# A change to a kernel

A Trainium2 kernel in raw Bass. Each change is traced through the code before it is run; then its result is given, and at the end why.

## The inputs

From the reference program:

~~~python
D_MODEL = 2048
BATCH = 1
SEQ = 256
DEPTH = 1
HEAD_DIM = 128
SB_HEADS = D_MODEL // (2 * HEAD_DIM)
GDN_HEADS = D_MODEL // (2 * HEAD_DIM)
SB_WIDTH = SB_HEADS * HEAD_DIM
GDN_WIDTH = GDN_HEADS * HEAD_DIM
D_MIX = SB_WIDTH + GDN_WIDTH
N_IN = 3 * SB_WIDTH + 4 * GDN_WIDTH + 2 * GDN_HEADS
SB_BLOCK = 128
SHORT_CONV = 4
CHUNK = 64
N_MEM = 256
X_HEADS = 4
X_HEAD_DIM = 128
X_WIDTH = X_HEADS * X_HEAD_DIM
D_FF = (11 * D_MODEL) // 4
FFN_CONV = 3
EPS = 1e-6
DEPTH_2 = 2
N_MIXERS = 2
BLOCK = 128
NEG_INF = -1e30
RMS_EPS = 1e-6
FOX_HEAD_DIM = 64
FOX_HEADS = D_MODEL // FOX_HEAD_DIM
FOX_WIDTH = FOX_HEADS * FOX_HEAD_DIM
FOX_IN = 4 * FOX_WIDTH + FOX_HEADS
SWA_HEAD_DIM = 64
SWA_Q_HEADS = D_MODEL // SWA_HEAD_DIM
SWA_KV_HEADS = SWA_Q_HEADS // 8
SWA_GROUP = SWA_Q_HEADS // SWA_KV_HEADS
SWA_WINDOW = 128
SWA_WIDTH = SWA_Q_HEADS * SWA_HEAD_DIM
SWA_KV_WIDTH = SWA_KV_HEADS * SWA_HEAD_DIM
SWA_IN = 2 * SWA_WIDTH + 2 * SWA_KV_WIDTH
ROPE_THETA = 500000.0
def setup_inputs(seed=0):
    out = dict(first_inputs(seed))
    for name, value in second_inputs(seed + 1).items():
        if name != "x":
            out[name + "_2"] = value
    return out
def setup_inputs(seed=0):
    import zlib
    import numpy as np
    out = dict(_drawn_inputs(seed))
    spreads = {}
    factors = {'mix_norm': 3.374,
     'gdn_norm': 6.485,
     'xattn_norm': 8.0,
     'mem_norm': 8.0,
     'ffn_norm': 3.947,
     'ffn_conv_bias': 4.081,
     'final_norm': 2.728,
     'norm_g_2': 6.32,
     'swa_sinks_2': 42.507,
     'final_g_2': 7.514}
    for name, (base, spread) in spreads.items():
        noise = np.random.default_rng([zlib.crc32(name.encode()), seed]).standard_normal(out[name].shape)
        drawn = base * np.exp(spread * noise) if base else spread * noise
        out[name] = __import__('jax').numpy.asarray(drawn.astype(out[name].dtype))
    for name, factor in factors.items():
        out[name] = (out[name] * factor).astype(out[name].dtype)
    return out
~~~

## The kernel

This version passes the check below. Parts that the changes do not touch are left out, as marked.

~~~python
from contextlib import ExitStack
import numpy as np
import concourse.bass as bass
from concourse import mybir
F = mybir.dt.float32
R = mybir.dt.float32r
ALU = mybir.AluOpType
ACTF = mybir.ActivationFunctionType
AX = mybir.AxisListType.X
T = 256
EPS = 1e-6
NRAW, NW, HI_AHEAD, LO_AHEAD, RAHEAD = 5, 6, 5, 4, 4
# ... lines 13 to 31 stand in the diff
    rot = np.zeros((128, 128), np.float32)
    for base in (0, 64):
        for a in range(8):
            rot[base + 8 + a, base + a] = -1.0
            rot[base + a, base + 8 + a] = 1.0
    c["rot"] = rot
    freq = (np.float32(500000.0) ** (-np.arange(8, dtype=np.float32) / np.float32(8))).astype(np.float32)
    ang = (np.arange(T, dtype=np.float32)[:, None] * freq[None, :]).astype(np.float32)
    cos, sin = np.cos(ang).T, np.sin(ang).T
    C = np.ones((128, T), np.float32)
    S = np.zeros((128, T), np.float32)
# ... lines 43 to 49 stand in the diff
P_FCONV = P_GCONV + 24 * 4
# ... lines 51 to 57 left out
def chunk_plan():
    out = [(f"g{x}0", 16) for x in "qkv"] + [("ba", 4)] + [(f"g{x}1", 16) for x in "qkv"]
# ... lines 60 to 85 left out
def weight_stream(w_in, w_out, w_xq, w_xkv, w_xo, w_up, w_down, fox_in, fox_out, swa_in, swa_out):
    def col(w, c0, n=512, r0=0, rows=None):
        return (w, c0, n, r0, rows or w.shape[0])
    src = {"xk": col(w_xkv, 0), "xv": col(w_xkv, 512), "ba": col(w_in, 7168, 16), "xq": col(w_xq, 0),
# ... lines 90 to 112 left out
    at = 0
    for key, k in plan:
        w, c0, n, r0, rows = src[key]
# ... lines 116 to 129 left out
        self.engine, self.seen = engine, {}
    def wait_ge(self, sem, value):
        if self.seen.get(sem.name, 0) < value:
            self.seen[sem.name] = value
            self.engine.wait_ge(sem, value)
def ticks(n):
    for _ in range(n):
        yield
# ... lines 138 to 165 left out
T_NORM = {0: 7, 1: END["wo3"] + 4, 2: END["xo3"] + 6, 4: END["fo3"] + 4}
# ... lines 167 to 175 stand in the diff
T_WO = [[ENDS[f"wo{n}", p] + 1 for p in range(2)] for n in range(4)]
# ... lines 177 to 196 left out
def program(nc, xT, memT, ws, par, cst, cscr, out):
    with ExitStack() as ctx:
        sem = lambda n: ctx.enter_context(nc.semaphore(n))
# ... lines 200 to 210 left out
        conv_ac, conv_ve, conv_done = (sem(n) for n in ("conv_ac", "conv_ve", "conv_done"))
        ba_pe, ba_ve, ba_ac = (sem(n) for n in ("ba_pe", "ba_ve", "ba_ac"))
        l2_sq, l2_sum, l2_rs, l2_ve = (sem(n) for n in ("l2_sq", "l2_sum", "l2_rs", "l2_ve"))
        qd_pe, qd_ve, qd_ac, qd_po = (sem(n) for n in ("qd_pe", "qd_ve", "qd_ac", "qd_po"))
        rc_pe, rc_ve, rc_ac, rc_st = (sems(n, 2) for n in ("rc_pe", "rc_ve", "rc_ac", "rc_st"))
# ... lines 216 to 228 left out
        slots = [ctx.enter_context(nc.psum_tensor(f"main{i}", [128, 2, 512], F)) for i in range(2)]
        banks = [None] * 4 + [ctx.enter_context(nc.psum_tensor(f"ps{i}", [128, 512], F)) for i in range(4, 8)]
        off0 = (nc.sbuf_base + 31) // 32 * 32
        def at(name, kb, shape, dt=F):
            return nc.alloc_sbuf_tensor_at(name, [128] + shape, dt, offset=off0 + int(kb * 1024))
        XT, xs = at("XT", 0, [16, T]), at("xs", 0, [16, T])
# ... lines 235 to 241 stand in the diff
        RAW = at("RAW", 163, [NRAW, 1024])
        WH, WL = at("WH", 163 + 4 * NRAW, [NW, 512], R), at("WL", 163 + 4 * NRAW + 2 * NW, [NW, 512], R)
        M, MS = at("M", 80, [16, 2, T], R), at("MS", 112, [16, T])
        MH, ML = M[:, :, 0, :], M[:, :, 1, :]
        ACM, SQM = at("ACM", 142, [4, T]), at("SQM", 130, [4, T])
# ... lines 247 to 256 stand in the diff
        SBB = [at("SBB0", 128, [512]), at("SBB1", 132, [512])]
# ... lines 258 to 261 left out
        XP = [at("XP0", 142, [2, T]), at("XP1", 144, [2, T])]
        XPT = [at(f"XPT{n}", kb, [2, T]) for n, kb in enumerate((124, 126, 130, 132))]
        H = at("H", 48, [24, 2, T], R)
        HH, HL = H[:, :, 0, :], H[:, :, 1, :]
# ... lines 266 to 274 left out
        PP = [at("PP0", 128, [2, 384]), at("PP1", 131, [2, 384])]
# ... lines 276 to 279 left out
        GTF = [GT[:], FQ[0][:], AK[0][:], at("GT3", 96, [4, T])[:]]
# ... lines 281 to 294 stand in the diff
        def bc(ap, n):
            return ap.unsqueeze(2).to_broadcast(list(ap.shape) + [n])
# ... lines 297 to 302 stand in the diff
        raw = lambda j: RAW[:, j // 2 % NRAW, 512 * (j % 2):512 * (j % 2) + 512]
# ... lines 304 to 310 left out
        QSCALE = {"sq": 128.0 ** -0.5, "fq": 0.125, "wq": 0.125}
        def wide_to(key, part):
            k = slice(2 * part, 2 * part + 2)
# ... lines 314 to 329 left out
        A_STAGE = {"x": 0, "wo": 16, "xo": 32, "dn": 48, "fo": 64}
# ... lines 331 to 337 stand in the diff
            w = Waits(e)
# ... lines 339 to 363 left out
        def tensor_program(e):
            w = Waits(e)
            def mm(o, l, r, start=True):
                return e.matmul(o, l, r, start=start, stop=True, skip_group_check=True)
            def tr(o, i):
                return e.transpose(o, i, ident)
# ... lines 370 to 392 left out
            def main(j):
# ... lines 394 to 402 left out
                if form == "wide":
                    for r in range(2):
                        X = need(key, 2 * i + r)
# ... lines 406 to 410 left out
                elif form == "tokens":
                    n = 512 if key != "wkv" else 256
                    for r in range(512 // n):
                        kt, cols = i * 512 // n + r, slice(n * r, n * r + n)
                        X = need(key, kt)
# ... lines 416 to 420 left out
                else:
                    for r in range(4):
                        kt = 4 * i + r if form == "small" else i
                        X = need(key, kt)
# ... lines 425 to 430 left out
            def norm(i):
# ... lines 432 to 440 left out
                tr(b[:, 128:256], RB[:, 128:256]).then_inc(s_ntr, 1)
            def mem():
# ... lines 443 to 445 left out
                mm(b[:, 0:T], K["ones"], ACM[:, 0, :]).then_inc(s_msum, 1)
                yield from ticks(3)
                w.wait_ge(s_mrb, 1)
                tr(b[:, 0:128], RBm[:, 0:128])
                tr(b[:, 128:256], RBm[:, 128:256]).then_inc(s_mtr, 1)
            def ba():
                b = banks[6]
                w.wait_ge(s_evac, done("ba"))
                e.transpose(b[:, 0:16], RB2[0:16, 0:128], ident[0:16, 0:16])
                e.transpose(b[:, 16:32], RB2[0:16, 128:256], ident[0:16, 0:16]).then_inc(ba_pe, 1)
                yield from ticks(5)
# ... lines 457 to 560 stand in the diff
                q, k, v, b = SBQ[g], SBK[g], SBV[g], banks[6 + lane]
                A, B = SBA[lane], SBB[lane]
                for m in range(2):
# ... lines 564 to 570 left out
                    mm(b[:, 0:256], K["negtri"], B[:, 0:256], start=False)
                    mm(b[:, 128:256], K["negones"], B[:, 256:384], start=False)
                    mm(b[:, 256:384], K["negtri"], B[:, 256:384], start=False).then_inc(sb_pe[lane], 1)
# ... lines 574 to 636 left out
            def fox(g, p):
# ... lines 638 to 643 left out
                for h in range(2):
                    P = slice(64 * h, 64 * h + 64)
# ... lines 646 to 655 left out
            def swa(g, p):
# ... lines 657 to 663 left out
                for h in range(2):
                    P = slice(64 * h, 64 * h + 64)
# ... lines 666 to 676 left out
            def rope(key, part, r):
                w.wait_ge(s_scl, SCALED[key, part])
                b, src = rope_bank(key, part), wide_to(key, part)
                mm(b[:, 0:T], K["rot"], src[:, 0, :])
                mm(b[:, T:2 * T], K["rot"], src[:, 1, :], start=False).then_inc(rp_pe, 1)
                yield
            def fin_tiles(j):
                w.wait_ge(fin_ac, j + 1)
                for m in (2 * j, 2 * j + 1):
                    z = mm(banks[4][:, 0:T], K["ones"], SQ[:, m, :], start=False)
                z.then_inc(fin_pe, 1)
            def fin_sum():
                yield from ticks(8)
                w.wait_ge(s_fold, 6)
                mm(banks[4][:, 0:T], K["ones"], ACC[:, 0, :])
                yield from ticks(END["w23"] - END["w22"] - 9)
# ... lines 693 to 699 stand in the diff
# ... lines 700 to 707 left out
        def vector_program(e):
# ... lines 709 to 714 left out
            def tt(o, a, b, op):
                return e.tensor_tensor(o, a, b, op)
            def ts(o, a, s, op):
                return e.tensor_scalar(o, a, s, None, op)
            def stt(o, a, s, b, op0, op1):
                return e.scalar_tensor_tensor(o, a, s, b, op0, op1)
# ... lines 721 to 726 left out
            def evac(key, part):
                c = CHUNK[key, part]
                P, form = slots[c % 2], form_of(key, part)
# ... lines 730 to 844 left out
            def ba():
                yield
                w.wait_ge(ba_pe, 1)
                e.tensor_copy(SM[:, 160:192], banks[6][:, 0:32]).then_inc(ba_ve, 1)
                w.wait_ge(ba_ve, 1)
                tt(ey, BB[:, :, 8:16], bm(PAR[:, P_DT:P_DT + 8], 2), ALU.add).then_inc(ba_ve, 1)
                yield
                w.wait_ge(ba_ac, 1)
                ts(ex, ex, 1.0, ALU.add).then_inc(ba_ve, 1)
                w.wait_ge(ba_ve, 3)
                e.reciprocal(beta, ex).then_inc(ba_ve, 1)
                yield
                w.wait_ge(ba_ac, 5)
                stt(gg, ey, 0.0, gg, ALU.max, ALU.add).then_inc(ba_ve, 1)
                w.wait_ge(ba_ve, 5)
                tt(gg, gg, bm(al, 2), ALU.mult).then_inc(ba_ve, 1)
                w.wait_ge(ba_ve, 6)
                ts(gg, gg, -1.0, ALU.mult).then_inc(ba_ve, 1)
                yield from ticks(3)
                b = banks[6]
                w.wait_ge(ba_pe, 2)
                e.tensor_copy(SM[:, 40:56], b[:, 0:16]).then_inc(ba_ve, 1)
                w.wait_ge(ba_ve, 8)
                tt(ks, b[:, 16:32].rearrange("p (b h) -> p b h", b=2), gc, ALU.subtract).then_inc(ba_ve, 1)
                yield
                w.wait_ge(ba_ac, 7)
                tt(bg, ex, beta, ALU.mult).then_inc(ba_ve, 1)
            def l2norm(i, x, g):
                src = {"q": GQ, "k": GK}[x]
                for p in range(2):
                    h = 4 * g + 2 * p
                    v = fl(src[:, h:h + 2, :])
                    yield from ticks(4)
                    w.wait_ge(l2_rs, i + p + 1)
                    tt(v, v, NT1[:], ALU.mult).then_inc(l2_ve, 1)
                    yield from ticks(2)
            def gout(g):
                for p in range(2):
                    v = fl(GQ[:, 4 * g + 2 * p:4 * g + 2 * p + 2, :])
                    yield from ticks(4)
# ... lines 885 to 948 stand in the diff
                    yield
# ... lines 950 to 959 stand in the diff
            def gz(n):
                for j in (2 * n, 2 * n + 1):
# ... lines 962 to 964 left out
                    tt(GQ[:, j, :], GQ[:, j, :], ZS[:, j, :], ALU.mult).then_inc(gz_mul, 1)
                    w.wait_ge(s_Zh, j + 1)
                    tt(BL[:, 8 + j, :], GQ[:, j, :], BH[:, 8 + j, :].bitcast(F), ALU.subtract).then_inc(s_Z, 1)
# ... lines 968 to 996 left out
            def x_head(n):
                b, P = banks[4 + n], XP[n % 2]
# ... lines 999 to 1114 left out
            def swa(g, p):
                m = 4 * g + p
                lane, i = m % SWA_LANES, m // SWA_LANES
                S = PPw[lane]
# ... lines 1119 to 1127 left out
            def gate(g, late):
                kind, gt = ("w", GTS[g]) if late else ("f", GTF[g])
# ... lines 1130 to 1153 left out
            e.memset(epsq, float(np.log(128.0 ** -0.5))).then_inc(s_init, 1)
# ... lines 1155 to 1163 left out
                    evac(key, part)
# ... lines 1165 to 1171 stand in the diff
            parts += [(T_WO[n][p], residual("wo", n, p, "xattn_norm")) for n in range(4) for p in range(2)]
# ... lines 1173 to 1191 left out
        def scalar_program(e):
# ... lines 1193 to 1198 left out
            def act(o, i, f, bias=0.0, scale=1.0, accum=None):
                name = LNEXP if f in (ACTF.Exp, ACTF.Ln) else SILU if f == ACTF.Silu else table[0]
                if name != table[0]:
                    table[0] = name
                    e.preload_act_table_set(name)
                return e.activation(o, i, f, bias=bias, scale=scale, accum_out=accum)
            def copy(o, i, scale=1.0):
                return act(o, i, ACTF.Copy, scale=scale)
# ... lines 1207 to 1237 left out
            def conv(x, g):
# ... lines 1239 to 1251 left out
                for j in range(4):
                    o = dst[:, 4 * g + j, :]
                    w.wait_ge(conv_ve, 4 * m + j + 1)
                    act(o, o, ACTF.Silu).then_inc(conv_done, 1)
            def ba():
                yield
                w.wait_ge(ba_ve, 1)
                act(ex, BB[:, :, 0:8], ACTF.Exp, scale=-1.0).then_inc(ba_ac, 1)
                act(al, PAR[:, P_ALOG:P_ALOG + 8], ACTF.Exp).then_inc(ba_ac, 1)
                yield
                w.wait_ge(ba_ve, 2)
                act(gg, ey, ACTF.Abs).then_inc(ba_ac, 1)
                w.wait_ge(ba_ac, 3)
                act(gg, gg, ACTF.Exp, scale=-1.0).then_inc(ba_ac, 1)
                w.wait_ge(ba_ac, 4)
                act(gg, gg, ACTF.Ln, bias=one1).then_inc(ba_ac, 1)
                yield from ticks(4)
# ... lines 1269 to 1274 stand in the diff
                    h = 4 * g + 2 * p
                    v = fl(src[:, h:h + 2, :])
                    w.wait_ge(conv_done, 4 * m + 4)
# ... lines 1278 to 1285 left out
                    act(NT1[:], NT1[:], ACTF.Exp, scale=-0.5, bias=epsq if x == "q" else 0.0).then_inc(l2_rs, 1)
                    yield from ticks(3)
            def gout(g):
                for p in range(2):
                    v = fl(GQ[:, 4 * g + 2 * p:4 * g + 2 * p + 2, :])
                    w.wait_ge(rc_ac[g], 4)
# ... lines 1292 to 1295 left out
                    z = act(NT1[:], banks[(6, 4)[g] + p][:], ACTF.Ln, bias=eps1, scale=1.0 / 128)
# ... lines 1297 to 1331 stand in the diff
                for j in (2 * n, 2 * n + 1):
# ... lines 1333 to 1340 stand in the diff
                    copy(BH[:, 8 + j, :], GQ[:, j, :]).then_inc(s_Zh, 1)
# ... lines 1342 to 1382 left out
            def x_head(n):
                b, P = halfs(banks[4 + n]), XP[n % 2]
# ... lines 1385 to 1496 left out
            def keys():
                yield from ticks(3)
                w.wait_ge(rp_done, 1)
                for g in range(4):
                    P = slice(64 * (g % 2), 64 * (g % 2) + 64)
# ... lines 1502 to 1526 left out
            def low(key, part):
# ... lines 1528 to 1538 left out
                copy(wide_to(key, part), slots[CHUNK[key, part] % 2][:, :, T:2 * T],
                     scale=QSCALE.get(key[:2], 1.0)).then_inc(s_low, 1)
# ... lines 1541 to 1544 left out
                    low(key, part)
# ... lines 1546 to 1552 stand in the diff
            parts += [(T_WO[n][p], residual("wo", n, p, "xattn_norm")) for n in range(4) for p in range(2)]
# ... lines 1554 to 1569 left out
        def pool_program(e):
# ... lines 1571 to 1576 left out
            def tt(o, a, b, op):
                return e.tensor_tensor(o, a, b, op)
# ... lines 1579 to 1606 left out
                yield
# ... lines 1608 to 1634 stand in the diff
                yield
# ... lines 1636 to 1682 left out
            def bias(g):
# ... lines 1684 to 1687 left out
                src = cscr[8 * g:8 * g + 8, :].rearrange("h t -> (h t)").rearrange("(a n) -> a n", a=1)
                e.dma_start(CB[:].rearrange("p h t -> p (h t)"), src.to_broadcast([128, 8 * T])).then_inc(s_cb, 16)
                yield
            def fox(g, p):
                lane, i = p % 2, 2 * g + p // 2
                S = PP[lane]
# ... lines 1694 to 1697 left out
            def swa(g, p):
                m = 4 * g + p
                lane, i = m % SWA_LANES, m // SWA_LANES
                S = PPw[lane]
# ... lines 1702 to 1706 left out
                e.affine_select(out=S[:, :, 128:256], in_=S[:, :, 128:256], **up).then_inc(wp_po[lane], 1)
            def rope(key, part, r):
# ... lines 1709 to 1711 left out
                tt(d, d, bm(ROPC, 2), ALU.mult).then_inc(rp_po, 1)
            def final(n):
                add_squares("w2", n)
                if n == 2:
                    w.wait_ge(s_acc, ACN["w2"] + 2)
# ... lines 1717 to 1723 stand in the diff
# ... lines 1724 to 1734 left out
            for k0, k1 in ((0, 2), (2, 4), (4, 5)):
                tt(XT[:, k0:k1, :], XT[:, k0:k1, :], bm(RB[:], k1 - k0), ALU.mult).then_inc(fin_po, 1)
# ... lines 1737 to 1742 left out
def kernel(**inputs):
# ... lines 1744 to 1749 left out
    rows = lambda v: _np.broadcast_to(v.reshape(1, -1), (128, v.size))
# ... lines 1751 to 1766 left out
    args["cscr"] = nc.dram_tensor("cscr", (32, 256), _mybir.dt.float32, kind="Internal").ap()
# ... lines 1768 to 1772 left out
~~~

## The check

Each version is built for the chip and then run in the instruction-level simulator with its race detector on. The run must end, and the outputs must be finite and agree with the reference within bounds. A version can fail by a data race, a semaphore race, a deadlock, NaN or inf, wrong values, a read of memory that it has not written, or a refusal by the build. The simulator fills memory that was never written with NaN and refuses most reads of bytes that still belong to an earlier tile. The race detector takes semaphore waits and drains, with what follows from them, as order. Queue order serves between TensorE's matmuls and transposes, except in the row-tile case below; on another engine it does not order a compute instruction's write after an earlier compute instruction's read, whatever the distance. It also counts as data races, when nothing orders them, two engines on one PSUM bank and 32-partition quadrant, reads included; two matmuls from different row tiles of one tiling mode into one bank and quadrant; and two Pool instructions in which different Q7 cores both read or both write the same 16 partitions, the cores being counted from each operand's start partition. A wait on an engine's compute instruction covers its earlier compute instructions. Most reads of SBUF or PSUM bytes last written under another tensor's name are refused, padding included.

## Change 1, to the kernel above

~~~diff
--- before.py
+++ after.py
@@ -13,19 +13,23 @@
 MINI = {"ba": 16, "ff": 32}
 LNEXP = "natural_log_exp_and_others"
 SILU = "silu_and_others"
-CONST = ["ident", "ones", "triB", "blk", "strict", "lm0", "lm1", "lm2", "lm3", "lm4", "lm5",
-         "negtri", "negones", "tri", "rot"]
+CONST = ["ident", "ones", "triB", "blk", "negtri", "negones", "tri", "rot"]
+PACKED = ["eye", "below", "upto", "lm0", "lm1", "lm2", "lm3", "lm4", "lm5"]
+C_ROPE = 128 * len(CONST) + 64 * len(PACKED)
 def constants():
     i = np.arange(128)[:, None]
     j = np.arange(128)[None, :]
     same = i // 64 == j // 64
     c = {
         "ident": i == j, "ones": (i >= 0) & (j >= 0), "triB": same & (i <= j), "blk": same,
-        "strict": same & (i > j), "tri": i <= j,
+        "tri": i <= j,
     }
+    i, j = np.arange(128)[:, None] % 64, np.arange(64)[None, :]
+    c |= {"eye": i == j, "below": i > j, "upto": i <= j}
     for n in range(6):
         s = 2 ** n
         c[f"lm{n}"] = (i // (2 * s) == j // (2 * s)) & (i // s % 2 == 1) & (j // s % 2 == 0)
+    i, j = np.arange(128)[:, None], np.arange(128)[None, :]
     c = {k: v.astype(np.float32) for k, v in c.items()}
     c["negtri"] = -(i >= j).astype(np.float32)
     c["negones"] = -np.ones((128, 128), np.float32)
@@ -43,7 +47,7 @@
     for base in (0, 8, 64, 72):
         C[base:base + 8] = cos
         S[base:base + 8] = sin
-    return np.ascontiguousarray(np.concatenate([c[k] for k in CONST] + [C, S], axis=1))
+    return np.ascontiguousarray(np.concatenate([c[k] for k in CONST + PACKED] + [C, S], axis=1))
 GAINS = ["mix_norm", "mem_norm", "xattn_norm", "ffn_norm", "final_norm", "n0", "n1", "final_g_2"]
 P_GAIN = 0
 P_GCONV = P_GAIN + 16 * len(GAINS)
@@ -167,9 +171,9 @@
 T_CONV = {(x, g): END[f"g{x}{g}"] + 1 for g in range(2) for x in "qkv"}
 T_BA = END["ba"] + 1
 T_L2 = {("q", 0): 24, ("k", 0): 40, ("q", 1): 76, ("k", 1): 92}
-T_QUAD = [61, 92, 123, 154]
-T_RECUR = [123, 186]
-T_GOUT = [144, 207]
+T_OCTET = [62, 104]
+T_RECUR = [105, 143]
+T_GOUT = [126, 164]
 T_SB = [157, END["sv1"] + 1]
 T_GZ = [ENDS[f"gz{n // 2}", n % 2] + 1 for n in range(4)]
 T_MEM = END["gz1"] + 10
@@ -235,7 +239,7 @@
         A, B = at("A", 16, [16, 2, T], R), at("B", 48, [16, 2, T], R)
         AH, AL, BH, BL = A[:, :, 0, :], A[:, :, 1, :], B[:, :, 0, :], B[:, :, 1, :]
         SQ, ACC, ACC2, SQ2 = at("SQ", 134, [4, T]), at("ACC", 138, [4, T]), at("ACC2", 142, [4, T]), at("SQ2", 128, [4, T])
-        CST = at("CST", 146, [len(CONST) * 128 + 512])
+        CST = at("CST", 146, [C_ROPE + 512])
         PAR = at("PAR", 156, [P_END])
         RB, RB2 = at("RB", 160, [T]), at("RB2", 161, [T])
         SM = at("SM", 162, [256])
@@ -247,10 +251,11 @@
         RBm = at("RBm", 128, [T])
         memK, memV = at("memK", 116, [4, T]), at("memV", 120, [2, 512])
         GQ, GK, GV = at("GQ", 80, [8, T]), at("GK", 88, [8, T]), at("GV", 96, [8, T])
-        WT, AT = at("WT", 104, [8, T]), at("AT", 112, [8, T])
-        PB = [at("PB0", 48, [4, 259]), at("PB1", 56, [4, 259])]
+        WT, AT = at("WT", 104, [8, T]), at("AT", 112, [2, 8, 64])
+        PB = [at("PB0", 48, [4, 259]), at("PB1", 58, [4, 259])]
         ZS = at("ZS", 120, [8, T])
-        t0, t1, t2, t3, t4, t5, t6 = (at(f"gt{i}", kb, [4, 128])[:] for i, kb in enumerate(range(64, 78, 2)))
+        t0, t1, t2, t3, t4 = (at(f"gt{i}", 64 + 2 * i, [8, 64])[:] for i in range(5))
+        t5, t6 = at("gt5", 53, [2, 4, 128])[:], at("gt6", 74, [2, 4, 128])[:]
         NT0, NT1 = at("NT0", 142, [512]), at("NT1", 144, [512])
         ST, VN = at("ST", 134, [8, 128]), at("VN", 138, [8, 128])
         SBA = [at("SBA0", 78, [512]), at("SBA1", 130, [512])]
@@ -281,14 +286,15 @@
         GTS = [GT[:]] + [AQ[:, 4 * g:4 * g + 4, :] for g in range(3)]
         CTN, FT = at("CTN", 104, [T]), at("FT", 105, [T])
         K = {n: CST[:, 128 * i:128 * i + 128] for i, n in enumerate(CONST)}
-        ROPC, ROPS = CST[:, 128 * len(CONST):128 * len(CONST) + T], CST[:, 128 * len(CONST) + T:]
+        ROPC, ROPS = CST[:, C_ROPE:C_ROPE + T], CST[:, C_ROPE + T:]
+        K |= {n: CST[:, 128 * len(CONST) + 64 * i:128 * len(CONST) + 64 * i + 64] for i, n in enumerate(PACKED)}
         gain = {n: PAR[:, P_GAIN + 16 * i:P_GAIN + 16 * i + 16] for i, n in enumerate(GAINS)}
         ident = K["ident"]
         RT, RTm = SM[:, 0:2], SM[:, 5:7]
         eps1, epsq, one1 = SM[:, 2:3], SM[:, 3:4], SM[:, 4:5]
         two = lambda a, b: SM[:, a:b].rearrange("p (b h) -> p b h", b=2)
         beta, gg, gc, bg, ks, ex, ey = (two(8 + 16 * i, 24 + 16 * i) for i in (0, 1, 2, 3, 4, 7, 8))
-        CD = SM[:, 88:120].rearrange("p (b c h) -> p b c h", b=2, c=2)
+        CD = SM[:, 88:120].rearrange("p (c b h) -> p c b h", b=2, c=2)
         al = SM[:, 152:160]
         BB = SM[:, 160:192].rearrange("p (b n) -> p b n", b=2)
         LF, CQ, LE = two(64, 128), two(128, 192), two(192, 256)
@@ -297,6 +303,7 @@
         def bm(ap, n):
             return ap.unsqueeze(1).to_broadcast([ap.shape[0], n, ap.shape[1]])
         fl = lambda a: a.rearrange("p a b -> p (a b)")
+        eight = lambda a: a.rearrange("p (a b) -> p a b", a=8)
         four = lambda a: a.rearrange("p (a b) -> p a b", a=4)
         halfs = lambda a: a.rearrange("p (a t) -> p a t", a=2)
         pair_of = lambda b: b[:, 0:256]
@@ -331,7 +338,7 @@
         B_STAGE = {"g": 0, "x": 8, "f": 12, "w": 28}
         CONVS = [("q", 0), ("k", 0), ("v", 0), ("q", 1), ("k", 1), ("v", 1)]
         L2S = [("q", 0), ("k", 0), ("q", 1), ("k", 1)]
-        Q_PE, Q_VE, Q_AC, Q_PO = 22, 23, 9, 8
+        Q_PE, Q_VE, Q_AC, Q_PO = 25, 28, 11, 9
         S_PE, S_VE, S_AC, S_PO = 3, 1, 2, 2
         F_PE, F_VE, F_AC, F_PO = 3, 4, 2, 1
         def sync_program(e):
@@ -457,104 +464,121 @@
                 w.wait_ge(ba_ve, 7)
                 g2 = SM[:, 24:40]
                 mm(b[:, 0:16], K["triB"], g2)
-                mm(b[:, 16:32], K["blk"], g2).then_inc(ba_pe, 1)
+                mm(b[:, 16:32], K["blk"], g2)
+                mm(b[:, 32:48], K["ones"][0:64, :], g2[0:64, :])
+                mm(banks[7][:, 0:16], K["ones"][64:128, :], g2[64:128, :]).then_inc(ba_pe, 1)
             def l2norm(i, g):
                 for p in range(2):
                     yield from ticks(2)
                     w.wait_ge(l2_sq, i + p + 1)
+                    if g:
+                        w.wait_ge(ba_ve, 9)
+                        w.wait_ge(ba_ac, 8)
                     mm(banks[(4, 6)[g] + p][:], K["ones"], NT0[:]).then_inc(l2_sum, 1)
                     yield from ticks(4)
             def gout(g):
                 for p in range(2):
                     yield from ticks(2)
                     w.wait_ge(l2_sq, 9 + 2 * g + p)
+                    w.wait_ge(rc_st[g], 5)
                     mm(banks[(6, 4)[g] + p][:], K["ones"], NT0[:]).then_inc(l2_sum, 1)
                     yield from ticks(3)
-            def quad(i):
-                g, b = divmod(i, 2)
-                H, tsl = range(4 * g, 4 * g + 4), slice(128 * b, 128 * b + 128)
+            def octet(g):
                 X, Z = banks[4], banks[5]
-                q = lambda n: slice(128 * n, 128 * n + 128)
-                ve, ac, po = Q_VE * i, Q_AC * i, Q_PO * i
+                H, rows = range(4 * g, 4 * g + 4), (slice(0, 64), slice(64, 128))
+                ve, ac, po = Q_VE * g, Q_AC * g, Q_PO * g
+                def cells(o, l, r):
+                    for n in range(8):
+                        for P in rows:
+                            z = mm(o[P, 64 * n:64 * n + 64], l[P, n, :], r[P, n, :] if len(r.shape) == 3 else r[P, :])
+                    z.then_inc(qd_pe, 1)
+                def grams(o, r):
+                    for b in range(2):
+                        for n, h in enumerate(H):
+                            for c, P in enumerate(rows):
+                                tok = slice(128 * b + 64 * c, 128 * b + 64 * c + 64)
+                                z = mm(o[P, 64 * (4 * b + n):64 * (4 * b + n) + 64], GK[:, h, tok], r[:, h, tok])
+                    z.then_inc(qd_pe, 1)
+                def turned(o, src, b):
+                    for n, h in enumerate(H):
+                        z = tr(o[:, 128 * n:128 * n + 128], src[:, h, 128 * b:128 * b + 128])
+                    z.then_inc(qd_pe, 1)
                 yield
                 w.wait_ge(l2_ve, 4 * g + 4)
-                w.wait_ge(qd_ve, ve + 1)
-                mm(X[:], K["ones"], fl(t0)).then_inc(qd_pe, 1)
-                if i:
+                w.wait_ge(qd_ve, ve + 2)
+                if g:
                     w.wait_ge(qd_ac, ac)
-                for n, h in enumerate(H):
-                    z = mm(Z[:, q(n)], GK[:, h, tsl], GK[:, h, tsl])
-                z.then_inc(qd_pe, 1)
+                mm(X[:], K["ones"], fl(t6[:, 0]))
+                mm(Z[:], K["ones"], fl(t6[:, 1])).then_inc(qd_pe, 1)
                 yield from ticks(2)
-                w.wait_ge(qd_ve, ve + 2)
-                w.wait_ge(qd_ac, ac + 1)
-                for n, h in enumerate(H):
-                    z = mm(X[:, q(n)], GK[:, h, tsl], GQ[:, h, tsl])
-                z.then_inc(qd_pe, 1)
+                w.wait_ge(qd_ve, ve + 3)
+                w.wait_ge(qd_ac, ac + 2)
+                grams(X, GK)
+                grams(Z, GQ)
+                yield from ticks(4)
+                w.wait_ge(conv_done, 12 * g + 12)
+                w.wait_ge(qd_ve, ve + 7)
+                turned(X, GV, 0)
+                w.wait_ge(qd_ve, ve + 8)
+                turned(Z, GV, 1)
                 yield from ticks(2)
-                w.wait_ge(conv_done, 12 * g + 12)
-                w.wait_ge(qd_ve, ve + 6)
-                for n, h in enumerate(H):
-                    z = tr(Z[:, q(n)], GV[:, h, tsl])
-                z.then_inc(qd_pe, 1)
-                w.wait_ge(qd_ve, ve + 7)
-                for n, h in enumerate(H):
-                    z = tr(X[:, q(n)], GK[:, h, tsl])
-                z.then_inc(qd_pe, 1)
-                yield from ticks(2)
-                w.wait_ge(qd_ve, ve + 10)
-                for n in range(4):
-                    z = tr(Z[:, q(n)], t3[:, n, :])
-                z.then_inc(qd_pe, 1)
+                w.wait_ge(qd_ve, ve + 11)
+                turned(X, GK, 0)
+                w.wait_ge(qd_ve, ve + 12)
+                turned(Z, GK, 1)
+                yield from ticks(3)
+                w.wait_ge(qd_ve, ve + 14)
+                cells(X, t3, K["eye"])
                 yield from ticks(2)
                 for lev in range(1, 6):
-                    w.wait_ge(qd_po, po + 3 + lev)
-                    w.wait_ge(qd_ve, ve + (13 if lev == 1 else 10 + 2 * lev))
+                    w.wait_ge(qd_po, po + 4 + lev)
+                    w.wait_ge(qd_ve, ve + (17 if lev == 1 else 14 + 2 * lev))
+                    cells(Z, t2, t4)
+                    if lev > 1:
+                        cells(X, t4, K["eye"])
+                    yield from ticks(2)
+                    w.wait_ge(qd_ac, ac + 4 + lev)
+                    if lev > 1:
+                        w.wait_ge(qd_ve, ve + 15 + 2 * lev)
+                    cells(Z, t3, t0)
+                    yield from ticks(2)
+                w.wait_ge(qd_ve, ve + 26)
+                for b, o in enumerate((X, Z)):
                     for n in range(4):
-                        z = mm(X[:, q(n)], t2[:, n, :], t4[:, n, :])
+                        for P in rows:
+                            z = mm(o[P, 128 * n:128 * n + 128], t4[P, 4 * b + n, :], t5[P, b, n, :])
                     z.then_inc(qd_pe, 1)
-                    if lev > 1:
-                        for n in range(4):
-                            z = tr(Z[:, q(n)], t4[:, n, :])
-                        z.then_inc(qd_pe, 1)
-                    yield from ticks(2)
-                    w.wait_ge(qd_ac, ac + 3 + lev)
-                    if lev > 1:
-                        w.wait_ge(qd_ve, ve + 11 + 2 * lev)
-                    for n in range(4):
-                        z = mm(X[:, q(n)], t3[:, n, :], t0[:, n, :])
-                    z.then_inc(qd_pe, 1)
-                    yield from ticks(2)
-                w.wait_ge(qd_ve, ve + 22)
-                for n in range(4):
-                    z = mm(X[:, q(n)], t4[:, n, :], t5[:, n, :])
-                z.then_inc(qd_pe, 1)
-                for n in range(4):
-                    z = mm(Z[:, q(n)], t6[:, n, :], t4[:, n, :])
+                yield from ticks(2)
+                w.wait_ge(qd_ve, ve + 28)
+                for n in range(8):
+                    for o, P in zip((X, Z), rows):
+                        z = mm(o[:, 64 * n:64 * n + 64], t6[P, n // 4, n % 4, :], t4[P, n, :])
                 z.then_inc(qd_pe, 1)
             def recur(g):
-                X, Z = banks[(6, 4)[g]], banks[(7, 5)[g]]
-                w.wait_ge(qd_ve, Q_VE * (2 * g + 2))
-                w.wait_ge(qd_ac, Q_AC * (2 * g + 2))
+                X, O = banks[(6, 4)[g]], banks[(7, 5)[g]]
+                w.wait_ge(l2_rs, 8)
+                w.wait_ge(qd_ve, Q_VE * (g + 1))
+                w.wait_ge(qd_ac, Q_AC * (g + 1))
                 for c in range(4):
                     b, P = c // 2, slice(64 * (c % 2), 64 * (c % 2) + 64)
                     cs, ds = slice(64 * c, 64 * c + 64), slice(128 * b, 128 * b + 128)
                     w.wait_ge(rc_st[g], c + 1)
-                    w.wait_ge(rc_ac[g], c)
                     for n in range(4):
                         h = 4 * g + n
                         z = mm(X[P, 128 * n:128 * n + 128], WT[:, h, cs], ST[:, h, :])
                     z.then_inc(rc_pe[g], 1)
+                    w.wait_ge(rc_ac[g], c)
+                    for n in range(4):
+                        h = 4 * g + n
+                        mm(O[:, 64 * n:64 * n + 64], ST[:, h, :], GQ[:, h, cs])
                     yield from ticks(2)
                     w.wait_ge(rc_ve[g], c + 1)
                     for n in range(4):
                         h = 4 * g + n
-                        z = mm(Z[:, 128 * n:128 * n + 128], GK[P, h, ds], VN[P, h, :])
+                        z = mm(X[:, 128 * n:128 * n + 128], GK[P, h, ds], VN[P, h, :])
                     z.then_inc(rc_pe[g], 1)
                     for n in range(4):
-                        h = 4 * g + n
-                        mm(X[:, 64 * n:64 * n + 64], ST[:, h, :], GQ[:, h, cs])
-                        z = mm(X[:, 64 * n:64 * n + 64], VN[P, h, :], AT[P, h, cs], start=False)
+                        z = mm(O[:, 64 * n:64 * n + 64], VN[P, 4 * g + n, :], AT[P, g, 4 * b + n, :], start=False)
                     z.then_inc(rc_pe[g], 1)
                     yield from ticks(3)
             def sb(g, lane):
@@ -693,7 +717,7 @@
                 fin_tiles(0)
             parts = [(T_NORM[i], norm(i)) for i in NORMS]
             parts += [(T_L2[x], l2norm(2 * i, x[1])) for i, x in enumerate(L2S)]
-            parts += [(T_BA, ba())] + [(T_QUAD[i], quad(i)) for i in range(4)]
+            parts += [(T_BA, ba())] + [(T_OCTET[g], octet(g)) for g in range(2)]
             parts += [(T_RECUR[g], recur(g)) for g in range(2)] + [(T_GOUT[g], gout(g)) for g in range(2)]
             parts += [(T_SB[g] + 3 * lane, sb(g, lane)) for g in range(2) for lane in range(2)]
             parts += [(T_MEM, mem())] + [(T_HEAD[n], x_head(n)) for n in range(4)] + [(T_HEAD_OUT, x_out())]
@@ -885,64 +909,69 @@
                     w.wait_ge(l2_rs, 9 + 2 * g + p)
                     stt(v, v, PAR[:, P_GNORM:P_GNORM + 1], NT1[:], ALU.mult, ALU.mult).then_inc(l2_ve, 1)
                     yield
-            def quad(i):
-                g, b = divmod(i, 2)
-                h4, tsl = slice(4 * g, 4 * g + 4), slice(128 * b, 128 * b + 128)
-                X, Z = four(banks[4]), four(banks[5])
-                pe, ve, ac, po = Q_PE * i, Q_VE * i, Q_AC * i, Q_PO * i
+            def octet(g):
+                h4 = slice(4 * g, 4 * g + 4)
+                X, Z = banks[4], banks[5]
+                pe, ve, po = Q_PE * g, Q_VE * g, Q_PO * g
+                by_head = lambda a: a.rearrange("p (b n) j -> p b n j", b=2)
                 w.wait_ge(ba_ve, 10)
-                w.wait_ge(ba_ac, 7)
-                if i:
+                w.wait_ge(ba_ac, 8)
+                if g:
                     w.wait_ge(qd_pe, pe)
-                tt(t0, bm(K["triB"], 4), bc(gg[:, b, h4], 128), ALU.mult).then_inc(qd_ve, 1)
+                for b in range(2):
+                    tt(t6[:, b], bm(K["triB"], 4), bc(gg[:, b, h4], 128), ALU.mult).then_inc(qd_ve, 1)
                 yield from ticks(2)
                 w.wait_ge(qd_pe, pe + 1)
-                tt(t0, X, bc(gc[:, b, h4], 128), ALU.subtract).then_inc(qd_ve, 1)
-                w.wait_ge(qd_ve, ve + 2)
+                for b, o in enumerate((X, Z)):
+                    for c in range(2):
+                        P = slice(64 * c, 64 * c + 64)
+                        z = tt(t0[P, 4 * b:4 * b + 4, :], four(o[:])[P, :, 64 * c:64 * c + 64], bc(gc[P, b, h4], 64), ALU.subtract)
+                z.then_inc(qd_ve, 1)
+                w.wait_ge(qd_ve, ve + 3)
                 ts(t1, t0, 0.0, ALU.max).then_inc(qd_ve, 1)
                 ts(t2, t0, 0.0, ALU.min).then_inc(qd_ve, 1)
-                yield
-                w.wait_ge(qd_ac, ac + 1)
-                e.tensor_copy(CD[:, b, :, h4], t3[:, :, 63:128:64].rearrange("p h c -> p c h")).then_inc(qd_ve, 1)
-                yield
+                yield from ticks(3)
+                w.wait_ge(qd_po, po + 1)
+                tt(by_head(t1), by_head(t1), beta[:, :, h4].unsqueeze(3).to_broadcast([128, 2, 4, 64]), ALU.mult).then_inc(qd_ve, 1)
                 w.wait_ge(qd_pe, pe + 2)
-                w.wait_ge(qd_po, po + 1)
-                for n in range(4):
-                    z = stt(t1[:, n, :], Z[:, n, :], beta[:, b, 4 * g + n:4 * g + n + 1], t1[:, n, :], ALU.mult, ALU.mult)
-                z.then_inc(qd_ve, 1)
+                w.wait_ge(qd_ve, ve + 6)
+                tt(t1, eight(X[:]), t1, ALU.mult).then_inc(qd_ve, 1)
                 w.wait_ge(qd_pe, pe + 3)
                 w.wait_ge(qd_po, po + 2)
-                tt(AT[:, h4, tsl], X, t2, ALU.mult).then_inc(qd_ve, 1)
+                tt(AT[:, g], eight(Z[:]), t2, ALU.mult).then_inc(qd_ve, 1)
                 yield
                 w.wait_ge(qd_ve, ve + 7)
-                tt(t2, t1, bm(K["lm0"], 4), ALU.mult).then_inc(qd_ve, 1)
-                w.wait_ge(qd_ve, ve + 8)
-                w.wait_ge(qd_po, po + 3)
-                tt(t3, bm(ident, 4), t2, ALU.subtract).then_inc(qd_ve, 1)
-                yield
-                w.wait_ge(qd_pe, pe + 4)
-                tt(t5, Z, bc(beta[:, b, h4], 128), ALU.mult).then_inc(qd_ve, 1)
-                w.wait_ge(qd_pe, pe + 5)
-                tt(t6, X, bc(bg[:, b, h4], 128), ALU.mult).then_inc(qd_ve, 1)
-                tt(GK[:, h4, tsl], X, bc(ks[:, b, h4], 128), ALU.mult).then_inc(qd_ve, 1)
+                tt(t2, t1, bm(K["lm0"], 8), ALU.mult).then_inc(qd_ve, 1)
+                w.wait_ge(qd_ve, ve + 9)
+                tt(t3, bm(K["eye"], 8), t2, ALU.subtract).then_inc(qd_ve, 1)
                 yield from ticks(2)
-                w.wait_ge(qd_pe, pe + 6)
-                e.tensor_copy(t4, Z).then_inc(qd_ve, 1)
-                yield
+                w.wait_ge(qd_po, po + 4)
+                for b, o in enumerate((X, Z)):
+                    w.wait_ge(qd_pe, pe + 4 + b)
+                    tt(t5[:, b], four(o[:]), bc(beta[:, b, h4], 128), ALU.mult).then_inc(qd_ve, 1)
+                yield
+                for b, o in enumerate((X, Z)):
+                    yield
+                    w.wait_ge(qd_pe, pe + 6 + b)
+                    tt(t6[:, b], four(o[:]), bc(bg[:, b, h4], 128), ALU.mult).then_inc(qd_ve, 1)
+                    tt(GK[:, h4, 128 * b:128 * b + 128], four(o[:]), bc(ks[:, b, h4], 128), ALU.mult).then_inc(qd_ve, 1)
+                yield from ticks(2)
+                w.wait_ge(qd_pe, pe + 8)
+                e.tensor_copy(t4, eight(X[:])).then_inc(qd_ve, 1)
                 for lev in range(1, 6):
-                    yield
+                    yield from ticks(2)
                     if lev > 1:
-                        w.wait_ge(qd_pe, pe + 4 + 3 * lev)
-                        e.tensor_copy(t3, Z).then_inc(qd_ve, 1)
+                        w.wait_ge(qd_pe, pe + 6 + 3 * lev)
+                        e.tensor_copy(t3, eight(X[:])).then_inc(qd_ve, 1)
                     yield from ticks(2)
-                    w.wait_ge(qd_pe, pe + 5 + 3 * lev)
-                    tt(t4, t4, X, ALU.subtract).then_inc(qd_ve, 1)
-                    yield
-                yield
-                w.wait_ge(qd_pe, pe + 21)
-                e.tensor_copy(GV[:, h4, tsl], X).then_inc(qd_ve, 1)
+                    w.wait_ge(qd_pe, pe + (10 if lev == 1 else 7 + 3 * lev))
+                    tt(t4, t4, eight(Z[:]), ALU.subtract).then_inc(qd_ve, 1)
+                yield from ticks(2)
+                for b, o in enumerate((X, Z)):
+                    w.wait_ge(qd_pe, pe + 23 + b)
+                    e.tensor_copy(GV[:, h4, 128 * b:128 * b + 128], four(o[:])).then_inc(qd_ve, 1)
             def recur(g):
-                X, Z = banks[(6, 4)[g]], banks[(7, 5)[g]]
+                X = banks[(6, 4)[g]]
                 for c in range(4):
                     b, P = c // 2, slice(64 * (c % 2), 64 * (c % 2) + 64)
                     ds = slice(128 * b, 128 * b + 128)
@@ -950,10 +979,10 @@
                     w.wait_ge(rc_pe[g], 3 * c + 1)
                     tt(VN[P, 4 * g:4 * g + 4, :], four(X[P, :]), GV[P, 4 * g:4 * g + 4, ds], ALU.add).then_inc(rc_ve[g], 1)
                     yield from ticks(2)
-                    w.wait_ge(rc_pe[g], 3 * c + 3)
+                    w.wait_ge(rc_pe[g], 3 * c + 2)
                     for n in range(4):
                         h = 4 * g + n
-                        z = stt(ST[:, h, :], ST[:, h, :], CD[:, b, c % 2, h:h + 1], Z[:, 128 * n:128 * n + 128],
+                        z = stt(ST[:, h, :], ST[:, h, :], CD[:, c % 2, b, h:h + 1], X[:, 128 * n:128 * n + 128],
                                 ALU.mult, ALU.add)
                     z.then_inc(rc_st[g], 1)
                     yield from ticks(2)
@@ -1165,7 +1194,7 @@
             parts = [(T_XPREP, xprep())] + [(T_NORM[i], norm(i)) for i in NORMS]
             parts += [(T_CONV[x], conv(*x)) for x in CONVS]
             parts += [(T_L2[x], l2norm(2 * i, *x)) for i, x in enumerate(L2S)]
-            parts += [(T_BA, ba())] + [(T_QUAD[i], quad(i)) for i in range(4)]
+            parts += [(T_BA, ba())] + [(T_OCTET[g], octet(g)) for g in range(2)]
             parts += [(T_RECUR[g], recur(g)) for g in range(2)] + [(T_GOUT[g], gout(g)) for g in range(2)]
             parts += [(T_SB[g] + 3 * lane, sb(g, lane)) for g in range(2) for lane in range(2)]
             parts += [(T_GZ[n], gz(n)) for n in range(4)] + [(T_MEM, mem())]
@@ -1269,6 +1298,8 @@
                 w.wait_ge(ba_ve, 9)
                 act(ks, ks, ACTF.Exp).then_inc(ba_ac, 1)
                 act(ex, gc, ACTF.Exp).then_inc(ba_ac, 1)
+                act(SM[:, 88:104], banks[6][:, 32:48], ACTF.Exp)
+                act(SM[:, 104:120], banks[7][:, 0:16], ACTF.Exp).then_inc(ba_ac, 1)
             def l2norm(i, x, g):
                 src, m = {"q": GQ, "k": GK}[x], CONVS.index((x, g))
                 for p in range(2):
@@ -1297,35 +1328,35 @@
                     w.wait_ge(a_own, own(z))
                     act(NT1[:], NT1[:], ACTF.Exp, scale=-0.5).then_inc(l2_rs, 1)
                     yield from ticks(2)
-            def quad(i):
-                g, b = divmod(i, 2)
-                h4, tsl = slice(4 * g, 4 * g + 4), slice(128 * b, 128 * b + 128)
-                X, Z = four(banks[4]), four(banks[5])
-                pe, ve, ac = Q_PE * i, Q_VE * i, Q_AC * i
+            def octet(g):
+                h4 = slice(4 * g, 4 * g + 4)
+                X, Z = banks[4], banks[5]
+                pe, ve = Q_PE * g, Q_VE * g
                 yield from ticks(2)
                 w.wait_ge(qd_pe, pe + 1)
-                w.wait_ge(qd_ve, ve + 2)
-                act(t3, X, ACTF.Exp).then_inc(qd_ac, 1)
-                yield
-                w.wait_ge(qd_ve, ve + 4)
+                for b, o in enumerate((X, Z)):
+                    act(t5[:, b], four(o[:]), ACTF.Exp).then_inc(qd_ac, 1)
+                yield from ticks(2)
+                w.wait_ge(qd_ve, ve + 5)
                 act(t1, t1, ACTF.Exp, scale=-1.0).then_inc(qd_ac, 1)
                 act(t2, t2, ACTF.Exp).then_inc(qd_ac, 1)
+                yield from ticks(7)
+                for lev in range(1, 6):
+                    yield from ticks(4)
+                    w.wait_ge(qd_pe, pe + (9 if lev == 1 else 5 + 3 * lev))
+                    copy(t0, eight(Z[:])).then_inc(qd_ac, 1)
                 yield from ticks(6)
-                for lev in range(1, 6):
-                    yield
-                    w.wait_ge(qd_pe, pe + (7 if lev == 1 else 3 + 3 * lev))
-                    copy(t0, X).then_inc(qd_ac, 1)
-                    yield from ticks(3)
-                yield
-                w.wait_ge(qd_pe, pe + 22)
-                copy(WT[:, h4, tsl], Z, scale=-1.0).then_inc(qd_ac, 1)
+                w.wait_ge(qd_pe, pe + 25)
+                for c, o in enumerate((X, Z)):
+                    to = WT[:, h4, :].rearrange("p h (b c j) -> p c b h j", b=2, c=2)[:, c]
+                    copy(to, o[:].rearrange("p (b h j) -> p b h j", b=2, h=4), scale=-1.0).then_inc(qd_ac, 1)
             def recur(g):
-                X = banks[(6, 4)[g]]
+                O = banks[(7, 5)[g]]
                 for c in range(4):
                     cs = slice(64 * c, 64 * c + 64)
                     yield from ticks(3)
                     w.wait_ge(rc_pe[g], 3 * c + 3)
-                    copy(GQ[:, 4 * g:4 * g + 4, cs], four(X[:, 0:256])).then_inc(rc_ac[g], 1)
+                    copy(GQ[:, 4 * g:4 * g + 4, cs], four(O[:, 0:256])).then_inc(rc_ac[g], 1)
                     yield from ticks(2)
             def gz(n):
                 w.wait_ge(s_scl, SCALED[f"gz{n // 2}", n % 2])
@@ -1333,8 +1364,8 @@
                     act(ZS[:, j, :], ZS[:, j, :], ACTF.Silu).then_inc(gz_silu, 1)
                 for j in (2 * n, 2 * n + 1):
                     yield
-                    w.wait_ge(qd_pe, Q_PE * 4)
-                    w.wait_ge(qd_ve, Q_VE * 4)
+                    w.wait_ge(qd_pe, Q_PE * 2)
+                    w.wait_ge(qd_ve, Q_VE * 2)
                     if j == 7:
                         w.wait_ge(sb_pe[0], S_PE * 4)
                     w.wait_ge(gz_mul, j + 1)
@@ -1546,7 +1577,7 @@
             parts = [(T_XPREP, xprep())] + [(T_NORM[i], norm(i)) for i in NORMS]
             parts += [(T_CONV[x], conv(*x)) for x in CONVS]
             parts += [(T_L2[x], l2norm(2 * i, *x)) for i, x in enumerate(L2S)]
-            parts += [(T_BA, ba())] + [(T_QUAD[i], quad(i)) for i in range(4)]
+            parts += [(T_BA, ba())] + [(T_OCTET[g], octet(g)) for g in range(2)]
             parts += [(T_RECUR[g], recur(g)) for g in range(2)] + [(T_GOUT[g], gout(g)) for g in range(2)]
             parts += [(T_SB[g] + 3 * lane, sb(g, lane)) for g in range(2) for lane in range(2)]
             parts += [(T_GZ[n], gz(n)) for n in range(4)] + [(T_MEM, mem())]
@@ -1608,27 +1639,27 @@
             def residual(stage, n):
                 add_squares(stage, n)
                 yield
-            def quad(i):
-                g, b = divmod(i, 2)
-                h4, tsl = slice(4 * g, 4 * g + 4), slice(128 * b, 128 * b + 128)
-                pe, ve, ac, po = Q_PE * i, Q_VE * i, Q_AC * i, Q_PO * i
-                yield from ticks(3)
-                w.wait_ge(qd_ac, ac + 2)
-                tt(t1, t1, bm(K["strict"], 4), ALU.mult).then_inc(qd_po, 1)
+            def octet(g):
+                h4 = slice(4 * g, 4 * g + 4)
+                pe, ve, ac = Q_PE * g, Q_VE * g, Q_AC * g
+                yield from ticks(4)
                 w.wait_ge(qd_ac, ac + 3)
-                tt(t2, t2, bm(K["triB"], 4), ALU.mult).then_inc(qd_po, 1)
+                tt(t1, t1, bm(K["below"], 8), ALU.mult).then_inc(qd_po, 1)
+                w.wait_ge(qd_ac, ac + 4)
+                tt(t2, t2, bm(K["upto"], 8), ALU.mult).then_inc(qd_po, 1)
                 yield
                 w.wait_ge(qd_pe, pe + 3)
-                tt(GQ[:, h4, tsl], GQ[:, h4, tsl], t3, ALU.mult).then_inc(qd_po, 1)
-                yield from ticks(3)
-                w.wait_ge(qd_ve, ve + 9)
-                tt(t2, t1, bm(K["lm1"], 4), ALU.mult).then_inc(qd_po, 1)
+                for b in range(2):
+                    q = GQ[:, h4, 128 * b:128 * b + 128]
+                    tt(q, q, t5[:, b], ALU.mult).then_inc(qd_po, 1)
                 yield from ticks(2)
+                w.wait_ge(qd_ve, ve + 10)
+                tt(t2, t1, bm(K["lm1"], 8), ALU.mult).then_inc(qd_po, 1)
+                yield from ticks(4)
                 for lev in range(1, 5):
-                    yield
-                    w.wait_ge(qd_pe, pe + (7 if lev == 1 else 3 + 3 * lev))
-                    tt(t2, t1, bm(K[f"lm{lev + 1}"], 4), ALU.mult).then_inc(qd_po, 1)
-                    yield from ticks(3)
+                    yield from ticks(4)
+                    w.wait_ge(qd_pe, pe + (9 if lev == 1 else 5 + 3 * lev))
+                    tt(t2, t1, bm(K[f"lm{lev + 1}"], 8), ALU.mult).then_inc(qd_po, 1)
             def recur(g):
                 w.wait_ge(s_nsum, 1)
                 e.memset(ST[:, 4 * g:4 * g + 4, :], 0.0).then_inc(rc_st[g], 1)
@@ -1717,7 +1748,7 @@
                     fold(ACC).then_inc(s_fold, 1)
                 yield
             parts = [(T_XPREP, xprep())] + [(T_NORM[i], norm(i)) for i in NORMS]
-            parts += [(T_QUAD[i], quad(i)) for i in range(4)] + [(T_RECUR[g] - 1, recur(g)) for g in range(2)]
+            parts += [(T_OCTET[g], octet(g)) for g in range(2)] + [(T_RECUR[g] - 1, recur(g)) for g in range(2)]
             parts += [(T_SB[g] + 3 * lane, sb(g, lane)) for g in range(2) for lane in range(2)]
             parts += [(END["gz1"], reload()), (T_MEM, mem())]
             parts += [(T_WO[n][1] + 2, residual("wo", n)) for n in range(4)] + [(T_XO[n] + 3, residual("xo", n)) for n in range(4)]
~~~

### Trace

1. The hunks in order.
 - Constants: "strict" goes; `PACKED` adds nine 64-column tables; `C_ROPE` = 128·8+64·9 = 1600.
 - Schedule: `T_OCTET` replaces `T_QUAD`; `T_RECUR` and `T_GOUT` move earlier.
 - SBUF: `CST` is resized, `AT` becomes [2,8,64], `PB1` moves to 58, `gt0`-`gt4` become [8,64], `gt5` sits at 53, `gt6` at 74.
 - `K`, `ROPC`, `CD`, and counts 25/28/11/9.
 - TensorE: `ba` gains two matmuls (banks 6 and 7), `l2norm` and `gout` gain waits, `octet`, `recur`.
 - VectorE, ScalarE, Pool: `octet`, `recur`, `CD` by Exp, `gz` totals.

2. Space. `CST` holds 1600+512 = 2112 floats = 8448 B = 8.25 KiB, from 146 to 154.25; `PAR` starts at 156. `ROPC` is 1600:1856 and `ROPS` 1856:2112. `gt0`..`gt4` are 2 KiB each, 64 to 74. `gt6` is 2·4·128·4 = 4 KiB, 74 to 78; `SBA0` starts at 78. `gt5` is 53 to 57. `PB0` holds 4·259·4 = 4144 B, 48 to 52.05; `PB1` is 58 to 62.05. None of these overlap. `AT` is 4 KiB, 112 to 116; `memK` starts at 116.

3. `B` also spans 48 to 112, and its stage slots lie there. Is `gt5` at 53 to 57 written while B slices are live? BH row r takes 2 KiB at 48+2r, so `gt5` covers rows 2 to 4 and `gt6` covers 13 and 14. The gz copy writes `BH[:, 8+j]`, 64 to 80, and waits for `qd_pe` 50 and `qd_ve` 56. The B_STAGE "g" entry is 0, so rows 0 to 7 hold the heads' gated output or sb output. The printed gz text writes 8+j for GDN, leaving 0..7 for sb. sb starts at tick 157 while octet 1 starts at 104. Who writes rows 2 to 4 is in left-out sb lines; its start is after octet 1 in schedule, and the wait is unseen. The old `PB1` at 56 to 60 needed protection against sb's output only as far as conv; the gt block from 64 lies past rows 0 to 7. Could sb's output for heads 0..3 write 48 to 56 while octet 1 still uses `gt5`? `T_SB[0]` is 157. Octet 1 last reads t5 in TensorE increments 23 and 24. sb reads `SBA0` at 78 and banks 6 and 7. recur 1 uses banks 4 and 5 and gout 1 banks 4 and 5, while sb uses banks 6 and 7 after gout 0. In TensorE program order sb comes after octet 1, so any sb output that waits on its late matmuls follows. A TensorE wait covers the earlier ones. It closes by queue position, if ticks hold.

4. TensorE counts for octet: ones 1, grams 2 and 3, turned 4 to 7, cells 8. Level 1: cells(Z) 9, cells(Z,t3,t0) 10. Level 2: 11, 12, 13. Level 5: 20, 21, 22. Then 23, 24, and final 25, which matches `Q_PE`. VectorE: t6 1,2; t0 3; t1 4; t2 5; beta 6; t1 7; AT 8; t2 9; t3 10; t5 11,12; t6 and GK 13 to 16; t4 17; level 1: 18; levels 2..5 two each, 19 to 26; GV 27, 28. ScalarE: 1,2; 3,4; 5 to 9; 10,11. Pool: 1,2; 3,4; 5; 6 to 9. All four match.

5. Level waits. Level 1 Z needs pool 5 and ve 17 (t4). Level 2 needs pool 6 and ve 18. Level 2's t4 update is 20: e.g. lev 3 waits 14+6 = 20. t3 copy at lev 2 is 19 = 15+4. VectorE lev 2 copy waits pe 12 = 6+6, update 13 = 7+6. ScalarE lev 2 waits 11 = 5+6 and its increment is ac 6 = 4+2. Pool waits the same 11 before rewriting t2. Does ScalarE at lev 2 overwrite t0 before cells(Z,t3,t0) of level 1 is done? pe 11 covers 10.

6. Banks. Does ScalarE read Z while TensorE writes Z? Level 1: pe 9, then TensorE's pe 10 waits ac 5. Next Z write at lev 2 waits ve 18, the subtraction. At lev 2, X by TensorE (12) follows; VectorE's copy of X at lev 1 is ve 17, waited. For X at lev 3, ve 20 covers 19. cells 8 writes X after ve 14, the GK read of X. Z at pe 9 waits ve 17, beyond 16.

7. Row-tile question: `cells` multiplies 64-row operands at partitions P into o[P]. Rows 0:64 with output 0:64 and rows 64:128 with output 64:128 are different row tiles in one bank but different quadrants, so this is no row-tile conflict. The final one, `mm(o[:, ...], t6[P], t4[P])` with P tied to o, keeps each bank to one row tile: X rows 0:64, Z rows 64:128. Prior writes to X with the other row tile: pe 24 wrote Z with both row tiles, each to its own quadrants. Z[0:64] by row tile 0, then Z[:] by row tile 64. Between them stands wait ve 28, by which VectorE has read after pe 24. X likewise. grams uses 128-row K, a different mode, with output o[P]; the earlier ones matmul is full. Full to half-mode at pe 8 to 9 is waited anyway.

8. `ba`: `mm(b[:, 32:48], ones[0:64], g2[0:64])` is row tile 0 into bank 6, following full 128-row matmuls; `banks[7]` gets row tile 64. The two half-row products are in separate banks, a deliberate separation. start=True on each clears bits only; data remain. ScalarE reads bank 6 32:48 after `ba_ve` 9 (VectorE's last read of bank 6), which itself waits `ba_pe` 2. No conflict with VectorE: ve 9 is the ks subtraction. Does ScalarE's increment order cover bank 7? `ba_pe` 2 is on the bank 7 matmul, through ve 9.

9. `CD` layout. Bank 6 yields sums of g over chunk 0, columns (b,h), to SM 88:104, c=0; 104:120 is c=1. `CD` "(c b h)" matches, and `SM[:,24:40]` is (b,h). `CD` readers in recur wait? VectorE octet waits `ba_ac` 8; increments were 7 before, so ks 6, ex 7, CD 8. Covered. The first Exp carries no increment, yet a later one covers it.

10. l2norm g=1 writes banks 6 and 7; it waits ba_ve 9 and ba_ac 8. l2norm 0 uses banks 4, 5. Octet 0 starts at tick 62, after l2 at 40, and waits `l2_ve` 4. recur 0 uses banks 6, 7, from 105, and l2 1 at 76 and 92; `w.wait_ge(l2_rs, 8)` says ScalarE has read both. Octet 1 at 104 waits `qd_ve` 30 and `qd_ac` 11, so banks 4 and 5 are drained.

11. recur 0: X gets WT·ST in `X[P]`, K=128, waits st c+1. O waits `rc_ac` c. Then GK·VN with row tile P writes full X after ve c+1. ST update waits 3c+2; the next X write waits st c+2. O: first full-K mm with start=True over 64n columns, four starts; `n`'s start clears bits for the whole bank. Then after VN, `start=False` accumulates into O. Columns 0:64 had their bits cleared by n=1's start, and n=2, n=3 likewise! The PSUM page of the Trainium skill says that a `first_mm` matmul clears the bits of the whole 2 KiB bank on the quadrants written, and that when a second open group does so the first group loses its partial sum to an overwrite.

12. Run c=1, g=0, with `mm`'s default `start=True`. n=0 writes O 0:64 and sets its bits; n=1 clears the bank's bits and sets 64:128; n=2 and n=3 do the same. Only 192:256 stays set. After `rc_ve` 2, the `start=False` products overwrite 0:64, 64:128 and 128:192, and add only for n=3. The old code ran each start and its accumulate back to back per n, so no bits were lost. At c=0 `ST` is zero, by Pool's memset, so nothing is missing there. For c=1, 2 and 3, heads 0, 1, 2 of each group lose the ST·GQ term, the carried state. The intervening X matmuls touch another bank.

13. The remaining places. `gout` waits `rc_st` 5 (memset 1 plus four updates), so X is drained; O is covered by `rc_ac` 4 through ScalarE's square. WT: bank X holds chunk 0, Z chunk 1, and columns 64n with n=4b+h match the "b h j" view. `AT[P, g, 4b+n]` has the same layout as t2. Both Exp tables are finite on their clamped inputs, and the dropped term leaves finite numbers.

14. Forecast. The counts and waits balance, and the riskiest spatial move, `gt5`, shows no printed clash. The certain fault is on every schedule: six of eight GDN heads lose the inter-chunk term for 192 of 256 tokens. The gated norm rescales per head and does not restore it, so finite but wrong outputs are expected.

Verdict before the run: it gives wrong values (chance of passing: 4 in 100).

### Result

The version failed with a data race.

~~~text
PsumBankConflict: PSUM bank conflict (core 0): Activation READ(ps4) and the earlier DVE READ(ps4) both use PSUM bank 4, partitions 0-31, and nothing orders them: the earlier instruction is DVE instruction #152 and engine Activation is only synchronized with DVE instructions through #149.
Prior Instruction I-16666 : DVE TensorTensor wait:S[qd_pe]>=1 out=[dt.float32@gt0_80_set:[[512, 64], [1, 256]]] in=[dt.float32@ps4_set:[[512, 64], [128, 4], [1, 64]], dt.float32@SM_61_set+40:[[256, 64], [1, 4], [0, 64]]] op=AluOpType.subtract 
Current Instruction I-22116 : ACT Activation wait:S[qd_pe]>=1 out=[dt.float32@gt5_85_set:[[1024, 128], [1, 512]]] in=[dt.float32@ps4_set:[[512, 128], [1, 512]], 0, 1, 0] func=ActivationFunctionType.Exp  update:S[qd_ac]++1
~~~

## Trying a fix

The message names bank 4: VectorE's subtract into `gt0` and ScalarE's Exp into `gt5` both read it, each after `qd_pe>=1`. Octet 0 gives each engine that count alone. `quad` made its Exp wait for `qd_ve` at `ve + 2`, the subtract's count; the new `octet` dropped that wait. The subtracts' increment is now 3 and covers banks 4 and 5, so the Exps need `ve + 3`. VectorE needs no ScalarE result there, so this order cannot cycle. The same kind of slip: `AT` reads `t2` as increment 8, yet the `lm0` product rewrites `t2` after waiting only for 7. Steps 11 and 12 also hold: each start on `O` clears the other heads' bits, so only n=0 may start.

~~~diff
--- before.py
+++ after.py
@@ -571,5 +571,5 @@
                     for n in range(4):
                         h = 4 * g + n
-                        mm(O[:, 64 * n:64 * n + 64], ST[:, h, :], GQ[:, h, cs])
+                        mm(O[:, 64 * n:64 * n + 64], ST[:, h, :], GQ[:, h, cs], start=n == 0)
                     yield from ticks(2)
                     w.wait_ge(rc_ve[g], c + 1)
@@ -941,5 +941,5 @@
                 tt(AT[:, g], eight(Z[:]), t2, ALU.mult).then_inc(qd_ve, 1)
                 yield
-                w.wait_ge(qd_ve, ve + 7)
+                w.wait_ge(qd_ve, ve + 8)
                 tt(t2, t1, bm(K["lm0"], 8), ALU.mult).then_inc(qd_ve, 1)
                 w.wait_ge(qd_ve, ve + 9)
@@ -1335,4 +1335,5 @@
                 yield from ticks(2)
                 w.wait_ge(qd_pe, pe + 1)
+                w.wait_ge(qd_ve, ve + 3)
                 for b, o in enumerate((X, Z)):
                     act(t5[:, b], four(o[:]), ACTF.Exp).then_inc(qd_ac, 1)
~~~

The Exps now follow all four subtracts, and `t2` is rewritten only after `AT` has read it. On `O`, n=0 clears the bank's bits; n=1 to 3 find theirs clear, overwrite and set them, and the four `VN` products then add. No increment is added, so the totals 25, 28, 11 and 9 stand. Both added orders point backwards in time, so a deadlock is improbable. The remaining risk is a clash of `gt5` or a bank with left-out lines. Chance of passing: 77 in 100.

The patched version passed the check.

The run confirms that the three edits together pass; none was tested alone, the patched version was not run on a chip, and the lost-sum and `t2` faults were never reported by a run. The wait at `ve + 3` cures the race. It gives up some overlap: both Exps wait for the subtractions from both banks, where one increment per bank would let one engine read bank 4 while the other reads bank 5. No other place to mend shows in the printed lines.

## Why change 1 failed

The deciding rule is that two engines may not touch one PSUM bank and quadrant at once, reads included. It stands in the check's text and on the Trainium skill's PSUM page, which measured VectorE and ScalarE reads colliding on trn2, with `PSUM_COLLISION` raised and mostly wrong data, so a chip is at risk wherever the reads overlap. Before the change, `w.wait_ge(qd_ve, ve + 2)` ahead of `act(t3, X, ACTF.Exp)` protected these lines.

The trace in hindsight. The forecast was wrong, and so was step 14's statement that the counts and waits balance. Step 6 paired TensorE with ScalarE on Z and with VectorE, but never paired ScalarE with VectorE at `qd_pe` 1. Step 4 numbered the subtraction as `qd_ve` 3 but did not look for a reader of the same banks that needs it. Step 1 did not list the removed wait.

A second race was also missed. Step 4 numbered `AT` 8 and the write of `t2` 9, but no step checked the wait between them, whose `ve + 7` was kept from `quad`, where `AT` was 7. Queue order on VectorE does not order that write after the read. No run reported it, since the bank race was reported first; the patched version waits for `ve + 8`.

Step 7 puts the change to half-row products at pe 8 to 9. It is at pe 7 to 8, where `cells(X, t3, K["eye"])` waits for `ve + 14`. Step 3 has `B` span 48 to 112. Its [16, 2, 256] floats take 32 KiB, so it spans 48 to 80, which agrees with the row addresses in the same step.

Steps 11 and 12 found a real fault by the skill's zero-region rule. Its wrong values were not seen in a run, since the race stopped the version first. The patched version lacks it: with `start=n == 0` the bank's bits are cleared once per chunk, by the first of the four `ST` products.

To carry over. When a rewrite drops or renumbers waits, pair every two engines that touch the same PSUM bank and quadrant, reads included and whatever counts they wait for, and find the wait that orders each pair. Recheck each constant kept from the old numbering against the increment it must now cover.
